# A change to a kernel

A Trainium2 kernel in Tile for eight cores. Each change is traced through the code before it is run; then its result is given, and at the end why.

## The inputs

From the reference program:

~~~python
D_MODEL = 1024
BATCH = 1
SEQ = 512
DEPTH = 2
CHUNK = 64
N_MIXERS = 2
N_A_LAYERS = (DEPTH + 1) // 2
N_B_LAYERS = DEPTH // 2
PLE_DIM = 256
FFN_HIDDEN = 2816
ML_HEADS = 4
ML_DQK = D_MODEL // 4
ML_DV = D_MODEL // 2
ML_INNER = ML_HEADS * ML_DV
ML_QK = ML_HEADS * ML_DQK
ML_CONV = 4
ML_IN_COLS = 2 * ML_QK + 2 * ML_INNER + 2 * ML_HEADS
GM_BLOCK = 128
GM_GROUPS = 8
GM_WIDTH = 2 * D_MODEL
GM_GDIM = GM_WIDTH // GM_GROUPS
DN_ALPHA = (2.0 * DEPTH) ** 0.25
DN_BETA = (8.0 * DEPTH) ** -0.25
LN_EPS = 1e-5
kernel_name = 'hybrid_mlstm_gmlp_macaron_deepnorm'
_drawn_inputs = setup_float32
def setup_float32(seed: int = 0) -> dict:
    key = jax.random.key(0)
    ks = jax.random.split(key, 32)
    nrm = lambda k, shape: jax.random.normal(k, shape, jnp.float32)
    D, F = D_MODEL, FFN_HIDDEN
    ml_b_in = 0.02 * nrm(ks[8], (N_A_LAYERS, ML_IN_COLS))
    ml_b_in = ml_b_in.at[:, -ML_HEADS:].add(jnp.linspace(3.0, 6.0, ML_HEADS, dtype=jnp.float32))
    return {
        'x': nrm(ks[0], (BATCH, SEQ, D)),
        'p': nrm(ks[1], (DEPTH, BATCH, SEQ, PLE_DIM)),
        'ln_g': 1.0 + 0.02 * nrm(ks[2], (DEPTH, 4, D)),
        'ln_b': 0.02 * nrm(ks[3], (DEPTH, 4, D)),
        'ffn1_wgu': nrm(ks[4], (DEPTH, D, 2 * F)) * D ** -0.5,
        'ffn1_wd': nrm(ks[5], (DEPTH, F, D)) * (F ** -0.5 * DN_BETA),
        'ffn2_wgu': nrm(ks[6], (DEPTH, D, 2 * F)) * D ** -0.5,
        'ffn2_wd': nrm(ks[7], (DEPTH, F, D)) * (F ** -0.5 * DN_BETA),
        'ml_w_in': nrm(ks[9], (N_A_LAYERS, D, ML_IN_COLS)) * D ** -0.5,
        'ml_b_in': ml_b_in,
        'ml_conv': nrm(ks[10], (N_A_LAYERS, ML_CONV, 2 * ML_QK)) * ML_CONV ** -0.5,
        'ml_norm_g': 1.0 + 0.02 * nrm(ks[11], (N_A_LAYERS, ML_INNER)),
        'ml_w_out': nrm(ks[12], (N_A_LAYERS, ML_INNER, D)) * (ML_INNER ** -0.5 * DN_BETA),
        'gm_w_in': nrm(ks[13], (N_B_LAYERS, D, 2 * GM_WIDTH)) * D ** -0.5,
        'gm_b_in': 0.02 * nrm(ks[14], (N_B_LAYERS, 2 * GM_WIDTH)),
        'gm_vn_g': 1.0 + 0.02 * nrm(ks[15], (N_B_LAYERS, GM_WIDTH)),
        'gm_vn_b': 0.02 * nrm(ks[16], (N_B_LAYERS, GM_WIDTH)),
        'gm_ws': nrm(ks[17], (N_B_LAYERS, GM_GROUPS, GM_BLOCK, GM_BLOCK)) * GM_BLOCK ** -0.5,
        'gm_bs': 1.0 + 0.02 * nrm(ks[18], (N_B_LAYERS, GM_GROUPS, GM_BLOCK)),
        'gm_w_out': nrm(ks[19], (N_B_LAYERS, GM_WIDTH, D)) * (GM_WIDTH ** -0.5 * DN_BETA),
        'ple_wp': nrm(ks[20], (DEPTH, PLE_DIM, D)) * (PLE_DIM ** -0.5 * DN_BETA),
        'ple_wg': nrm(ks[21], (DEPTH, D, D)) * D ** -0.5,
        'ple_bg': 0.02 * nrm(ks[22], (DEPTH, D)),
    }
def setup_float32(seed=0):
    import zlib
    import numpy as np
    out = dict(_drawn_inputs(seed))
    spreads = {}
    factors = {'ml_norm_g': 23.067,
     'gm_b_in': 7.543,
     'gm_vn_g': 37.043,
     'gm_vn_b': 39.154,
     'gm_bs': 34.094,
     'ple_bg': 24.51}
    for name, (base, spread) in spreads.items():
        noise = np.random.default_rng([zlib.crc32(name.encode()), seed]).standard_normal(out[name].shape)
        drawn = base * np.exp(spread * noise) if base else spread * noise
        out[name] = __import__('jax').numpy.asarray(drawn.astype(out[name].dtype))
    for name, factor in factors.items():
        out[name] = (out[name] * factor).astype(out[name].dtype)
    return out
def setup_inputs():
    return {k: jnp.asarray(v).astype(jnp.bfloat16) for k, v in setup_float32(0).items()}
~~~

## The kernel

This version passes the check below. Parts that the changes do not touch are left out, as marked.

~~~python
import heapq
import numpy as np
import concourse.bass as bass
from concourse import mybir
AF = mybir.ActivationFunctionType
OP = mybir.AluOpType
BF = mybir.dt.bfloat16
F32 = mybir.dt.float32
I32 = mybir.dt.int32
ET = mybir.EngineType
EIGHT = ("core_a", "core_b", "hbm")
D = 1024
FH = 2816
FS = 352
ALPHA = 4.0 ** 0.25
EPS = 1e-5
GROUP = [list(range(8))]
NQ = 4
J = 16
def input_shard_spec():
    return {
        "ffn1_wd": (None, EIGHT, None),
# ... lines 23 to 35 left out
    def __init__(self, gen, key, ready, n):
        self.gen, self.key, self.ready, self.n, self.end = gen, key, ready, n, ready
    def __lt__(self, other):
        return (self.ready, self.n) < (other.ready, other.n)
class Emitter:
    SEM = 0.13
    def __init__(self):
        self.now = 0.0
        self.free = {}
        self.heap = []
        self.n = 0
        self.cur = None
        self.fill = None
        self.idle = 0.0
        self.res = {"s": 3, "u": 3, "d": 1, "attn": 3, "dm": 2, "snd": 2}
    def take(self, tag):
        while not self.res[tag]:
            yield 0.05
        self.res[tag] -= 1
    def take_main(self, tag):
        while not self.res[tag]:
            self._jump()
        self.res[tag] -= 1
    def give(self, tag):
        self.res[tag] += 1
    def op(self, eng, dur):
        t0 = self.now if self.cur is None else self.cur.ready
        if eng == "PE":
            t0 = max(t0, self.now)
        end = max(self.free.get(eng, 0.0), t0) + dur
        self.free[eng] = end
        if eng == "PE":
            self.now = end
        if self.cur is not None:
            self.cur.end = max(self.cur.end, end)
        return end
    def start(self, gen, key=None, delay=0.0):
        self.n += 1
        heapq.heappush(self.heap, Chain(gen, key, self.now + self.SEM + delay, self.n))
# ... lines 75 to 77 left out
        ch.end = ch.ready
# ... lines 79 to 87 left out
    def tick(self):
        while self.heap and self.heap[0].ready <= self.now:
            self._step()
    def _jump(self):
        t = self.heap[0].ready
        if t > self.now:
            self.idle += t - self.now
            self.now = t
            if self.idle > 0.3 and self.fill:
                self.fill(self.idle)
                self.idle = 0.0
        self._step()
    def wait(self, key):
        self.idle = 0.0
        while any(h.key == key for h in self.heap):
            self._jump()
    def drain(self):
        while self.heap:
            self._jump()
def free_size(ap):
    n = 1
    for d in ap.shape[1:]:
        n *= d
    return n
class Modeled:
    def __init__(self, em, eng, real):
        self.em, self.eng, self.real = em, eng, real
    def __getattr__(self, name):
        f = getattr(self.real, name)
        if self.eng == "PE":
            def cost(o, a):
                return max(free_size(o) / 1950, 0.028) * (4 if len(a) > 1 and a[1].dtype == F32 else 1)
        elif self.eng == "ACT":
            def cost(o, a):
                return 0.1 + free_size(o) / 1200
        elif self.eng == "DVE":
            def cost(o, a):
                return 0.068 + free_size(o) / 960
        else:
            def cost(o, a):
                return 0.1 + free_size(o) / 500
        def call(*a, **k):
            o = k["out"] if "out" in k else a[0]
            self.em.op(self.eng, cost(o, a))
            return f(*a, **k)
        return call
def kernel(tc, ins, outs):
    nc = tc.nc
    V, S, T, G, SP = nc.vector, nc.scalar, nc.tensor, nc.gpsimd, nc.sync
    out = outs[0]
    ins = {k: v[tuple(slice(None) for _ in v.shape)] for k, v in ins.items()}
    em = Emitter()
    V, S, T, G = Modeled(em, "DVE", V), Modeled(em, "ACT", S), Modeled(em, "PE", T), Modeled(em, "Pool", G)
# ... lines 141 to 148 left out
    ):
        xT = [ap.tile([128, 8, 8, J], BF, name=f"xT{c}") for c in range(NQ)]
        rA = [ap.tile([128, 8, 8, J], BF, name=f"rA{c}") for c in range(NQ)]
        mst = [ap.tile([128, 8, 2], F32, name=f"mst{c}") for c in range(NQ)]
        gst = [ap.tile([128, 8, 2], F32, name=f"gst{c}") for c in range(NQ)]
        rP = [ap.tile([128, 8, J], BF, name=f"rP{c}") for c in range(NQ)]
        yo = ap.tile([128, 8, D], BF, name="yo")
# ... lines 156 to 158 left out
        ):
            sems = iter(cc.sems)
            def gather(dst, src, pattern):
                s = next(sems)
                inc = cc.remote_dma_broadcast_einops(dst, src, remote_sem=s, repeat=pattern)
                cc.wait_inc(s, inc, acquire=[dst])
            xin = [tp.tile([128, D], BF, name="xc")] + [yo[:, c, :] for c in range(1, NQ)]
            SP.dma_start(out=xin[0][:], in_=ins["x"][0][0:128, :])
            pid = nc.partition_id()
            head = pid // 2
            queue = []
            def wload(dst, src, paced=True):
                d = SP.dma_start(out=dst, in_=src)
                if paced and len(queue) >= 2:
                    tc.add_manual_dep(
                        d.ins, queue[-2].ins.name,
                        mybir.DependencyInfo(mybir.DependencyClass.Sync, mybir.DependencyReason.DATA),
                        reason="at most two weight loads ahead of an exchange")
                queue.append(d)
            kp = lambda a: a.rearrange("(k p) c -> p k c", p=128)
            def load_ffn(which, i, paced=True):
                wgu = wp.tile([128, 8, 2, FS], BF, name="wgu", bufs=2)
                src = ins[f"ffn{which}_wgu"][i]
                for kk in range(0, 8, 2):
                    rows = src[kk * 128:(kk + 2) * 128, :]
                    for gu in range(2):
                        wload(wgu[:, kk:kk + 2, gu, :], kp(rows[:, bass.ds(pid * FS + gu * FH, FS)]), paced)
                if not paced:
                    SP.dma_start(out=xin[1], in_=ins["x"][0][128:256, :])
                wd = wp.tile([128, 3, D], BF, name="wd", bufs=2)
                dsrc = ins[f"ffn{which}_wd"][i]
                for k in range(2):
                    wload(wd[:, k, :], dsrc[k * 128:(k + 1) * 128, :], paced)
                wload(wd[0:96, 2, :], dsrc[256:352, :], paced)
                return wgu, wd
            ffnw = {}
            ffnw[(1, 0)] = load_ffn(1, 0, paced=False)
            SP.dma_start(out=xin[2], in_=ins["x"][0][256:384, :])
            SP.dma_start(out=xin[3], in_=ins["x"][0][384:512, :])
            warm = cp.tile([1, 1], F32, name="warm")
            V.memset(warm[:], 0.0)
            S.activation(warm[:], warm[:], AF.Silu)
            xo_rows = cp.tile([64, D], BF, name="xo_rows")
            for c in range(NQ):
                nc.scalar.dma_start(out=xo_rows[c * J:(c + 1) * J, :], in_=ins["x"][0][bass.ds(pid * J + c * 128, J), :])
            rows1 = cp.tile([128, 128], BF, name="rows1")
            nc.scalar.dma_start(out=rows1[0:64, :], in_=ins["ln_g"].rearrange("i j (m p) -> (i j m) p", p=128))
            nc.scalar.dma_start(out=rows1[64:128, :], in_=ins["ln_b"].rearrange("i j (m p) -> (i j m) p", p=128))
            bin_ = ins["ml_b_in"][0]
            conv = ins["ml_conv"][0]
            rows2 = cp.tile([32, 128], BF, name="rows2")
            V.memset(rows2[:], 0.0)
            r1 = lambda a: a.rearrange("(m p) -> m p", p=128)
            for m in range(4):
                SP.dma_start(out=rows2[4 * m:4 * m + 4, :], in_=conv[0:4, bass.ds(head * 256 + (m // 2) * 1024 + (m % 2) * 128, 128)])
            SP.dma_start(out=rows2[16:18, :], in_=r1(ins["ml_norm_g"][0]))
            SP.dma_start(out=rows2[18:20, :], in_=r1(ins["gm_b_in"][0][bass.ds(pid * 256, 256)]))
            SP.dma_start(out=rows2[20:22, :], in_=r1(ins["gm_vn_g"][0]))
            SP.dma_start(out=rows2[22:24, :], in_=ins["ple_bg"])
            SP.dma_start(out=rows2[24:26, :], in_=r1(bin_[bass.ds(head * 256, 256)]))
            SP.dma_start(out=rows2[26:28, :], in_=r1(bin_[bass.ds(head * 256 + 1024, 256)]))
            SP.dma_start(out=rows2[28:30, :], in_=r1(bin_[bass.ds(pid * 256 + 4096, 256)]))
            wml = wp.tile([128, 8, 1026], BF, name="wml")
            msrc = ins["ml_w_in"][0]
            def mcol(dst, off):
                for kk in range(0, 8, 4):
                    wload(wml[:, kk:kk + 4, dst:dst + 256], kp(msrc[kk * 128:(kk + 4) * 128, bass.ds(off, 256)]), paced=False)
            mcol(0, head * 256)
            mlb = cp.tile([1, 258], BF, name="mlb")
            brow = lambda dst, off, n: SP.dma_start(out=mlb[:, dst:dst + n], in_=bin_[bass.ds(off, n)].unsqueeze(0))
            brow(0, pid * 256 + 2048, 256)
            brow(256, head + 6144, 1)
            brow(257, head + 6148, 1)
            mcol(256, head * 256 + 1024)
            with nc.allow_non_contiguous_dma(reason="two gate columns"):
                wload(wml[:, :, 1024:1025], kp(msrc[:, bass.ds(head + 6144, 1)]), paced=False)
                wload(wml[:, :, 1025:1026], kp(msrc[:, bass.ds(head + 6148, 1)]), paced=False)
            mcol(768, pid * 256 + 2048)
            mcol(512, pid * 256 + 4096)
            wmlo = wp.tile([128, 2, D], BF, name="wmlo")
            for k in range(2):
                wload(wmlo[:, k], ins["ml_w_out"][0][k * 128:(k + 1) * 128, :])
            ffnw[(2, 0)] = load_ffn(2, 0)
            def load_ple(i):
                wg = wp.tile([128, 8, 128], BF, name="wpg", bufs=2)
                wpp = wp.tile([128, 2, 128], BF, name="wpp", bufs=2)
                wload(wpp[:], kp(ins["ple_wp"][i]))
                wload(wg[:], kp(ins["ple_wg"][i]))
                return wg, wpp
            pin = []
            for i in range(2):
                t = cp.tile([128, NQ, 256], BF, name=f"pin{i}")
                wload(t[:], ins["p"][i, 0].rearrange("(c p) f -> p c f", p=128))
                pin.append(t)
            plew = [load_ple(0), load_ple(1)]
            gmv_row = cp.tile([1, 256], BF, name="gmv_row")
            SP.dma_start(out=gmv_row[:], in_=ins["gm_b_in"][0][bass.ds(pid * 256 + 2048, 256)].unsqueeze(0))
            ws_sb = cp.tile([128, 128], BF, name="ws_sb")
            SP.dma_start(out=ws_sb[:], in_=ins["gm_ws"][0, 0])
            bs_row = cp.tile([1, 128], BF, name="bs_row")
            SP.dma_start(out=bs_row[:], in_=ins["gm_bs"][0])
            vb_row = cp.tile([1, 256], BF, name="vb_row")
            SP.dma_start(out=vb_row[:], in_=ins["gm_vn_b"][0:1, :])
            btm = cp.tile([64, 256], BF, name="btm")
            for q in range(4):
                SP.dma_start(out=btm[q * J:(q + 1) * J, :], in_=ins["ln_b"][1, 3, q * 256:(q + 1) * 256].unsqueeze(0).to_broadcast([J, 256]))
            def load_gm():
                wgm = wp.tile([128, 8, 512], BF, name="wml")
                gsrc = ins["gm_w_in"][0]
                for uv in (1, 0):
                    for kk in range(0, 8, 4):
                        wload(wgm[:, kk:kk + 4, uv * 256:(uv + 1) * 256], kp(gsrc[kk * 128:(kk + 4) * 128, bass.ds(pid * 256 + uv * 2048, 256)]))
                wgmo = wp.tile([128, 2, D], BF, name="wmlo")
                for k in range(2):
                    wload(wgmo[:, k], ins["gm_w_out"][0][k * 128:(k + 1) * 128, :])
                return wgm, wgmo
            gmw = []
            ones = cp.tile([128, 128], BF, name="ones")
            V.memset(ones[:], 1.0)
            ident = cp.tile([128, 128], BF, name="ident")
            V.memset(ident[:], 1.0)
            G.affine_select(out=ident[:], in_=ident[:], pattern=[[-1, 128]], compare_op=OP.is_equal, fill=0.0, base=0, channel_multiplier=1)
            onesD = cp.tile([128, 128], BF, name="onesD")
            V.memset(onesD[:], 1.0 / D)
            onesf = cp.tile([128, 128], F32, name="onesf")
            V.memset(onesf[:], 1.0)
            zcol = cp.tile([128, 1], F32, name="zcol")
            V.memset(zcol[:], 0.0)
            triu = cp.tile([128, 128], F32, name="triu")
            V.memset(triu[:], 1.0)
            G.affine_select(out=triu[:], in_=triu[:], pattern=[[1, 128]], compare_op=OP.is_ge, fill=0.0, base=0, channel_multiplier=-1)
            big = cp.tile([128, 128], F32, name="big")
            V.memset(big[:], 0.0)
            G.affine_select(out=big[:], in_=big[:], pattern=[[1, 128]], compare_op=OP.is_ge, fill=1e30, base=0, channel_multiplier=-1)
            identf = cp.tile([128, 128], F32, name="identf")
            V.tensor_copy(identf[:], ident[:])
            def spin(n):
                t = pS.tile([128, 128], F32, name="s")
                for _ in range(n):
                    nc.tensor.matmul(t[:], ones[:], ones[:], start=True, stop=True)
            def fill(dt):
                if em.res["s"]:
                    spin(int(dt * 0.7 / 0.066))
            em.fill = fill
            x0 = [tp.tile([128, D], BF, name="xc")[:]] + [yo[:, NQ + c, :] for c in range(1, NQ)]
            x0 = [t.rearrange("p (m t) -> p m t", m=8) for t in x0]
            def load_x(c):
                em.take_main("s")
                em.take_main("s")
                t = [pS.tile([128, 4, 128], BF, name="s") for _ in range(2)]
                for m in range(8):
                    T.transpose(t[m // 4][:, m % 4], xin[c][:, m * 128:(m + 1) * 128], ident[:])
                em.tick()
                V.tensor_copy(x0[c][:, 0:4], t[0][:])
                if c:
                    S.copy(x0[c][:, 4:8], t[1][:])
                else:
                    V.tensor_copy(x0[c][:, 4:8], t[1][:])
                em.give("s")
                em.give("s")
            marks = {}
            xown = [None] * NQ
            xsend = [None] * NQ
            lnc = cp.tile([128, 128], F32, name="lnc")
            vec = cp.tile([128, 32], F32, name="vec")
            zg = cp.tile([128, 2], F32, name="zg")
            bgh = cp.tile([128, 2], F32, name="bgh")
            mhalf = cp.tile([128, 1], F32, name="mhalf")
            V.memset(mhalf[:], -0.5)
            zbh = cp.tile([128, 2], F32, name="zbh")
            dsel = cp.tile([128, J], F32, name="dsel")
            V.tensor_reduce(dsel[:], identf[:].rearrange("p (q j) -> p j q", j=J), mybir.AxisListType.X, OP.add)
            V.tensor_scalar(dsel[:], dsel[:], 9.0 / 64, None, OP.mult)
            xpad = [cp.tile([128, 4, 144], BF, name=f"xpad{q}") for q in range(2)]
            cd = cp.tile([128, 16, 128], BF, name="cd")
            pT = []
            pp = {}
            gmr = cp.tile([128, 2, 128], F32, name="gmr")
            wsT = cp.tile([128, 128], BF, name="wsT")
            def setup_own():
                yield from em.take("s")
                t = pS.tile([128, 8, 64], BF, name="s")
                for m in range(8):
                    T.transpose(t[:, m], xo_rows[:, m * 128:(m + 1) * 128], ident[0:64, 0:64])
                yield
                for c in range(NQ):
                    xo = tp.tile([128, 8, J], F32, name=f"xo{c}")
                    V.tensor_copy(xo[:], t[:, :, c * J:(c + 1) * J])
                    xown[c] = xo
                em.give("s")
                yield from em.take("s")
                t = pS.tile([128, 128], BF, name="s")
                T.transpose(t[:], rows1[:], ident[:])
                yield
                V.tensor_scalar(lnc[:, 0:64], t[:, 0:64], 0.375, None, OP.mult)
                V.tensor_copy(lnc[:, 64:128], t[:, 64:128])
                em.give("s")
            def setup_vec():
                yield from em.take("s")
                t = pS.tile([128, 32], BF, name="s")
                T.transpose(t[:], rows2[:], ident[0:32, 0:32])
                yield
                V.tensor_copy(vec[:], t[:])
                em.give("s")
                V.tensor_scalar(zg[:], vec[:, 16:18], 0.5 * 512 ** 0.5, None, OP.mult)
                V.tensor_scalar(vec[:, 20:22], vec[:, 20:22], 2048 ** 0.5, None, OP.mult)
                V.tensor_scalar(bgh[:], vec[:, 22:24], 0.5, None, OP.mult)
                V.tensor_scalar(zbh[:], vec[:, 28:30], 0.5, None, OP.mult)
                em.start(setup_conv(), key="conv")
            def setup_conv():
                for k in range(16):
                    E = G if k % 3 == 2 else V
                    E.tensor_scalar(cd[:, k], ident[:], vec[:, k:k + 1], None, OP.mult)
                    yield 0.2
            def setup_gm():
                for t in xpad:
                    G.memset(t[:], 0.0)
                yield from em.take("s")
                t = pS.tile([128, 128], BF, name="s")
# ... lines 378 to 384 left out
                t = pS.tile([1, 128], F32, name="s")
                T.matmul(t[:], ones[:, 0:1], wsT[:], start=True, stop=True)
                yield
                w1 = cp.tile([1, 128], F32, name="w1")
                V.tensor_copy(w1[:], t[:])
                em.give("s")
                vbf = cp.tile([1, 256], F32, name="vbf")
                V.tensor_copy(vbf[:], vb_row[:])
                bsf = cp.tile([1, 128], F32, name="bsf")
# ... lines 394 to 396 left out
                t = pS.tile([128, 2, 128], F32, name="s")
# ... lines 398 to 403 left out
            def setup_ple(i):
                pT = cp.tile([128, 2, 512], BF, name="pT")
                for c in range(NQ):
                    yield from em.take("s")
                    ps = pS.tile([128, 2, 128], BF, name="s")
# ... lines 409 to 415 left out
                ps = pS.tile([128, 512], F32, name="s")
# ... lines 417 to 419 left out
                t = cp.tile([128, 512], F32, name=f"pp{i}")
# ... lines 421 to 423 left out
            def rsqrt(va, w):
                sd = tp.tile([128, w], F32, name=f"sd{w}", bufs=4)
                V.tensor_scalar(sd[:].bitcast(I32), va.bitcast(I32), -0.5, 1597463007.0, OP.mult, OP.add)
                yield
                q = tp.tile([128, w], F32, name=f"rq{w}", bufs=4)
# ... lines 429 to 432 left out
                r = tp.tile([128, w], F32, name=f"rr{w}", bufs=4)
# ... lines 434 to 438 left out
            def ln(c, i, j, z, zs):
                yield from em.take("s")
                st = pS.tile([128, 2, J], F32, name="s")
# ... lines 442 to 444 left out
                va = tp.tile([128, J], F32, name="va", bufs=4)
                S.activation(va[:], st[:, 0], AF.Square)
                mu = st[:, 0].unsqueeze(1).to_broadcast([128, 8, J])
                if i == 1 and j == 3:
                    return (yield from ln_last(c, z, st, va, mu))
                yield
                V.scalar_tensor_tensor(va[:], st[:, 1], EPS, va[:], OP.add, OP.subtract)
                y = tp.tile([128, 8, J], F32, name="y", bufs=4)
                yield
                V.tensor_scalar(va[:], va[:], EPS, None, OP.max)
                V.tensor_tensor(y[:], z[:], mu, OP.subtract)
                em.give("s")
                col = (i * 4 + j) * 8
                g = lnc[:, col:col + 8].unsqueeze(2).to_broadcast([128, 8, J])
                b = lnc[:, 64 + col:64 + col + 8].unsqueeze(2).to_broadcast([128, 8, J])
                t_y = em.cur.end
                em.cur.end = em.cur.ready + 0.08
                yield
                done = []
                em.start(scale_y(y, g, done), delay=t_y - em.cur.ready)
                rs = yield from rsqrt(va[:], J)
                while not done:
                    yield 0.05
                V.tensor_tensor(y[:], y[:], rs[:].unsqueeze(1).to_broadcast([128, 8, J]), OP.mult)
                yield
                xs = tp.tile([128, 8, J], BF, name=f"xs{c}")
                V.tensor_tensor(xs[:], y[:], b, OP.add)
                xsend[c] = xs
                xn = tp.tile([128, 8, J], F32, name=f"xo{c}")
                G.tensor_tensor(xn[:], y[:], b, OP.add)
                xown[c] = xn
            def scale_y(y, g, done):
                yield
                G.tensor_tensor(y[:], y[:], g, OP.mult)
                done.append(1)
            def ln_last(c, z, st, va, mu):
                y = tp.tile([128, 8, J], F32, name="y", bufs=4)
                V.tensor_tensor(y[:], z[:], mu, OP.subtract)
                yield
                col = (4 + 3) * 8
                g = lnc[:, col:col + 8].unsqueeze(2).to_broadcast([128, 8, J])
                V.scalar_tensor_tensor(va[:], st[:, 1], EPS, va[:], OP.add, OP.subtract)
                em.give("s")
                yg = xpad[c % 2][:, :, 0:128].rearrange("p q (h f) -> p q h f", h=2)[:, :, :, 0:J]
                V.tensor_tensor(yg, y[:].rearrange("p (q h) j -> p q h j", q=4), g.rearrange("p (q h) j -> p q h j", q=4), OP.mult)
                yield
                rsd = tp.tile([128, 1], F32, name="rsd", bufs=4)
                junk = tp.tile([128, J], F32, name="rsj")
                V.scalar_tensor_tensor(junk[:], va[:], EPS, dsel[:], OP.max, OP.mult, accum_out=rsd[:])
                yield from em.take("s")
                ps = pS.tile([64, 2, 128], F32, name="s")
                xp = xpad[c % 2][:].rearrange("p q e -> p (q e)")
                for h in range(2):
                    for q in range(4):
                        u = (2 * q + h) * 64
                        T.matmul(ps[:, h], xp[:, u:u + 64], ident[:], start=q == 0, stop=q == 3)
                G.tensor_tensor(rsd[0:64], rsd[0:64], mhalf[0:64], OP.pow)
                yield 0.1
                return rsd, ps
            def zstats(z):
                zs = tp.tile([128, 8, 2, J], BF, name="zs", bufs=4)
                S.activation(zs[:, :, 1, :], z[:], AF.Square)
                V.tensor_copy(zs[:, :, 0, :], z[:])
                return zs
            def spread(c):
                gather(xT[c][:].rearrange("p r m j -> p r (m j)"), xsend[c][:].rearrange("p m j -> p (m j)"), "R p f -> S p R f")
            def reduce_ln(c, i, j, scale, pd):
                yield from em.take("snd")
                snd = tp.tile([128, 2, 8, 4, J], BF, name="snd", bufs=2)
                V.tensor_copy(snd[:, 0].rearrange("p s m j -> p m s j"), pd[0][:])
                S.copy(snd[:, 1].rearrange("p s m j -> p m s j"), pd[1][:])
                em.give("d")
                s = next(sems)
                inc = cc.remote_dma_broadcast_einops(
                    rA[c][:].rearrange("p r (q m) j -> p r q (m j)", q=2), snd[:].rearrange("p q r m j -> p q r (m j)"),
                    remote_sem=s, rearrange="R p q S f -> S p R q f")
                cc.wait_inc(s, inc, acquire=[rA[c][:]])
                em.give("snd")
                ax = tp.tile([128, 8, J], F32, name="ax", bufs=4)
                G.tensor_scalar(ax[:], xown[c][:], ALPHA, None, OP.mult)
                yield 1.6
                yield from em.take("s")
                ps = pS.tile([128, 8, J], F32, name="s")
# ... lines 528 to 530 left out
                z = tp.tile([128, 8, J], F32, name="z", bufs=4)
                h = V.scalar_tensor_tensor(z[:], ps[:], scale, ax[:], OP.mult, OP.add)
                if (c, i, j) == (3, 1, 2):
                    marks["z"] = h
                em.give("s")
                yield
# ... lines 537 to 539 left out
            def chain(c, i, j, scale, pd):
                yield from reduce_ln(c, i, j, scale, pd)
                spread(c)
                yield 1.5
            def chain_ple(c, i, pd, scale):
# ... lines 545 to 550 left out
                ps = pS.tile([128, 128], F32, name="s")
                for k in range(8):
                    T.matmul(ps[:].rearrange("p (r j) -> p r j", r=8), wg[:, k, :], xk(c, k), start=k == 0, stop=k == 7)
                yield
                th = tp.tile([128, 128], F32, name="pth", bufs=4)
                S.activation(th[:], ps[:], AF.Tanh, scale=0.5, bias=bgh[:, i:i + 1])
                em.give("s")
                yield
                gp = tp.tile([128, 8, J], BF, name="pgp", bufs=4)
                while i not in pp:
                    yield 0.1
                V.scalar_tensor_tensor(gp[:].rearrange("p r j -> p (r j)"), th[:], 1.0, pp[i][:, c * 128:(c + 1) * 128], OP.add, OP.mult)
                yield
                s = next(sems)
                inc = cc.remote_dma_broadcast_einops(rP[c][:], gp[:], remote_sem=s, rearrange="R p S f -> S p R f")
                cc.wait_inc(s, inc, acquire=[rP[c][:]])
                yield 0.8
                z = tp.tile([128, 8, J], F32, name="z", bufs=4)
                yield
                h = V.scalar_tensor_tensor(z[:], xown[c][:], ALPHA, rP[c][:], OP.mult, OP.add)
                if (c, i) == (3, 1):
                    marks["p"] = h
                yield
                zs = zstats(z)
                yield
                fin = yield from ln(c, i, 3, z, zs)
                if i == 0:
                    spread(c)
                    yield 1.5
                else:
                    rsd, ps = fin
                    ys = tp.tile([64, 256], BF, name="ys")
                    V.scalar_tensor_tensor(ys[:], ps[:].rearrange("p h f -> p (h f)"), rsd[0:64], btm[:], OP.mult, OP.add)
                    em.give("s")
                    dst = yo[0:64, 2 * c:2 * c + 2, :].rearrange("p a (b f) -> p (a b) f", f=256)
                    gather(dst, ys[:], "R p f -> S p R f")
                    yield 1.0
                    after = {0: "z", 1: "p"}.get(c)
                    while after and after not in marks:
                        yield 0.2
                    for q in range(4):
                        d = (nc.scalar if c == 3 and q % 2 else SP).dma_start(out=out[0][c * 128:(c + 1) * 128, q * 256:(q + 1) * 256].rearrange("(r j) f -> j r f", j=J), in_=dst[q * J:(q + 1) * J])
                        if after and q == 0:
                            tc.add_manual_dep(
                                d.ins, marks[after].ins.name,
                                mybir.DependencyInfo(mybir.DependencyClass.Sync, mybir.DependencyReason.DATA),
                                reason="the last quarter's exchanges come first")
            def down(w, hid, ksz, c):
                em.take_main("d")
                pd = [pD.tile([128, 4, 8, J], F32, name=f"d{q}") for q in range(2)]
                for k, sz in enumerate(ksz):
                    em.wait(("h", c, k))
                    for m in range(8):
                        T.matmul(pd[m // 4][:, m % 4].rearrange("p r j -> p (r j)"), w[0:sz, k, m * 128:(m + 1) * 128], hid[0:sz, k, :], start=k == 0 and m % 4 == 0, stop=k == len(ksz) - 1 and m % 4 == 3)
                    em.tick()
                return pd
            def xk(c, k, first=False):
                if first:
                    return x0[c][:, k, :]
                return xT[c][:, :, k, :]
            def ffn(c, w, first, outer=False, mid=None, tanh=False):
                wgu, wd = w
                hid = tp.tile([128, 3, 128], BF, name="hid", bufs=3)
                def act(ps, mt, sz):
                    sg = tp.tile([128, 128], BF, name="sg", bufs=3)
                    if tanh:
                        th = tp.tile([128, 128], F32, name="fth", bufs=3)
                        S.activation(th[0:sz], ps[0:sz, 0], AF.Tanh, scale=0.5)
                        yield
                        V.scalar_tensor_tensor(sg[0:sz], th[0:sz], 1.0, ps[0:sz, 0], OP.add, OP.mult)
                    else:
                        S.activation(sg[0:sz], ps[0:sz, 0], AF.Silu)
                    yield
                    V.tensor_tensor(hid[0:sz, mt, :], sg[0:sz], ps[0:sz, 1], OP.mult)
                    em.give("u")
                tiles = list(enumerate((128, 128, 96)))
                if outer:
                    pss = []
                    for _ in tiles:
                        em.take_main("u")
                        pss.append(pU.tile([128, 2, 128], F32, name="u"))
                    for kk in range(0, 8, 2):
                        for mt, sz in tiles:
                            for gu in range(2):
                                for k in (kk, kk + 1):
                                    T.matmul(pss[mt][0:sz, gu], wgu[:, k, gu, mt * 128:mt * 128 + sz], xk(c, k, first), start=k == 0 and gu == 0, stop=k == 7 and gu == 1)
                        em.tick()
                    for mt, sz in tiles:
                        em.start(act(pss[mt], mt, sz), key=("h", c, mt))
                else:
                    for mt, sz in tiles:
                        em.take_main("u")
                        ps = pU.tile([128, 2, 128], F32, name="u")
                        for gu in range(2):
                            o = ps[0:sz, gu]
                            for k in range(8):
                                T.matmul(o if first else o.rearrange("p (r j) -> p r j", r=8), wgu[:, k, gu, mt * 128:mt * 128 + sz], xk(c, k, first), start=k == 0, stop=k == 7)
                            em.tick()
                        em.start(act(ps, mt, sz), key=("h", c, mt))
# ... lines 650 to 652 left out
            qk = ap.tile([128, 4, 3 + 512], BF, name="qk")
            G.memset(qk[:, :, 0:3], 0.0)
            qkT = ap.tile([128, 4, 512], BF, name="qkT")
            vml = ap.tile([128, NQ, 257], BF, name="vml")
            V.memset(vml[:, :, 256:257], 1.0)
            acol = ap.tile([128, NQ], F32, name="acol")
            carry = {}
            convd = set()
            def token_runs(c):
                t = tp.tile([128, 8, 128], BF, name="xc")
                V.tensor_copy(t[:].rearrange("p m (r j) -> p m r j", r=8), xT[c][:].rearrange("p r m j -> p m r j"))
                return t
            def ml_gates(c, gt, box):
                f, ig = gt[:, 1:2], gt[:, 0:1]
                tiny = lambda n, w=1: tp.tile([128, w], F32, name=n, bufs=4)
# ... lines 668 to 698 left out
                nb = tp.tile([128, 2, 128], F32, name="nb")
                V.tensor_scalar(nb[:, 0], lf[:].to_broadcast([128, 128]), -1.0, None, OP.mult)
                V.tensor_copy(nb[:, 1], ig.to_broadcast([128, 128]))
                yield from em.take("s")
                gp = pS.tile([128, 132], F32, name="s")
# ... lines 704 to 706 left out
                T.matmul(gp[:, 0:128], nb[:, 0], triu[:], start=True, stop=False)
                T.matmul(gp[:, 0:128], nb[:, 1], identf[:], start=False, stop=True)
                F = tp.tile([128, 2], F32, name="gF")
                yield
                V.tensor_copy(F[:], gp[:, 128:130])
                V.tensor_tensor(acol[:, c:c + 1], ig, F[:, 0:1], OP.subtract)
                yield
                while c and c - 1 not in carry:
                    yield 0.1
                Mb = tp.tile([128, 128], F32, name="Mb")
                if c:
# ... lines 718 to 721 left out
                    yield
                V.tensor_tensor_scan(Mb[:], zcol[:].to_broadcast([128, 128]), gp[:, 0:128], m0[:] if c else 0.0, OP.add, OP.max)
                em.give("s")
                carry[c] = Mb[:, 127:128], F[:, 1:2]
                yield
                Mm = tp.tile([128, 128], F32, name="Mm")
                V.tensor_tensor(Mm[:], Mb[:], big[:], OP.add)
                junk = tp.tile([128, 128], F32, name="junk", bufs=1)
                ec = tiny("ec")
                V.scalar_tensor_tensor(junk[:], Mb[:], 1.0, identf[:], OP.mult, OP.mult, accum_out=ec[:])
                yield
                V.tensor_tensor(ec[:], ec[:], F[:, 0:1], OP.add)
                yield from em.take("dm")
                dm = tp.tile([128, NQ, 128], F32, name="dm", bufs=2)
                for s in range(c + 1):
                    S.activation(dm[:, s], Mm[:] if s == c else Mb[:], AF.Exp, bias=acol[:, s:s + 1], scale=-1.0)
                S.activation(ec[:], ec[:], AF.Exp, scale=-1.0)
                yield
                box.update(dm=dm, em=ec)
            def ml_proj(c, box):
                xc = token_runs(c)
                def qk_act(ps, q0):
                    for m in (q0, q0 + 1):
                        S.activation(qk[:, m, 3 + c * 128:3 + c * 128 + 128], ps[:, m - q0], AF.Identity, bias=vec[:, 24 + m:25 + m])
                    em.give("u")
                    yield
                def proj_qk(q0):
                    em.take_main("u")
                    ps = pU.tile([128, 2, 128], F32, name="u")
                    for m in (q0, q0 + 1):
                        for k in range(8):
                            T.matmul(ps[:, m - q0].rearrange("p (r j) -> p r j", r=8), wml[:, k, m * 128:(m + 1) * 128], xk(c, k), start=k == 0, stop=k == 7)
                        em.tick()
                    em.start(qk_act(ps, q0), key=("h", c))
                def conv_act(ps, q0, cc_):
                    th = tp.tile([128, 2, 128], F32, name="cth")
                    S.activation(th[:], ps[:], AF.Tanh, scale=0.5)
                    yield
                    V.scalar_tensor_tensor(qkT[:, q0:q0 + 2, cc_ * 128:(cc_ + 1) * 128], th[:], 1.0, ps[:], OP.add, OP.mult)
                    em.give("u")
                    yield
                    convd.add((c, q0))
                def conv_pe(q0):
                    em.take_main("u")
                    ps = pU.tile([128, 2, 128], F32, name="u")
                    for m in (q0, q0 + 1):
                        for t in range(4):
                            T.matmul(ps[:, m - q0], cd[:, 4 * m + t], qk[:, m, t + c * 128:t + c * 128 + 128], start=t == 0, stop=t == 3)
                    em.tick()
                    em.start(conv_act(ps, q0, c), key=("cv", c))
                em.wait("vec")
                def z_act(ps):
                    th = tp.tile([128, 2, 128], BF, name="zth")
                    for m in range(2):
                        S.activation(th[:, m], ps[:, m], AF.Tanh, scale=0.5, bias=zbh[:, m:m + 1])
                    em.give("u")
                    yield
                    for m in range(2):
                        V.tensor_scalar(gz[:, m], th[:, m], 1.0, zg[:, m:m + 1], OP.add, OP.mult)
                proj_qk(0)
                em.take_main("u")
                ps = pU.tile([128, 258], F32, name="u")
# ... lines 784 to 787 left out
                gt = tp.tile([128, 2], F32, name="gt")
# ... lines 789 to 793 left out
                gz = tp.tile([128, 2, 128], BF, name="gz", bufs=4)
                em.take_main("u")
                ps = pU.tile([128, 2, 128], F32, name="u")
# ... lines 797 to 806 left out
            def ml_attn(c, box, i, j):
# ... lines 808 to 811 left out
                ps = pS.tile([128, NQ, 128], F32, name="s")
# ... lines 813 to 817 left out
                pt = tp.tile([128, NQ, 128], BF, name="pt", bufs=3)
# ... lines 819 to 823 left out
                num = pU.tile([128, 257], F32, name="u")
# ... lines 825 to 827 left out
                tiny = lambda n, w=1: tp.tile([128, w], F32, name=n, bufs=4)
                rc, s2 = tiny("rc"), tiny("s2", 2)
                jk = tp.tile([128, 256], F32, name="jk", bufs=1)
                nums = tp.tile([128, 256], F32, name="nums", bufs=3)
# ... lines 832 to 843 left out
                sm = tiny("sm", 2)
                V.tensor_tensor(sm[:].unsqueeze(1), mst[c][:, bass.ds(head * 2, 1), :], mst[c][:, bass.ds(head * 2 + 1, 1), :], OP.add)
                yield
                va = tiny("mva")
# ... lines 848 to 858 left out
                hn = tp.tile([128, 256], BF, name="hn", bufs=3)
# ... lines 860 to 863 left out
                tps = pS.tile([128, 2, 128], BF, name="s")
# ... lines 865 to 867 left out
                hid = tp.tile([128, 2, 128], BF, name="mhid", bufs=3)
# ... lines 869 to 872 left out
                pd = [pD.tile([128, 4, 8, J], F32, name=f"d{q}") for q in range(2)]
                for k in range(2):
                    for m in range(8):
                        T.matmul(pd[m // 4][:, m % 4].rearrange("p r j -> p (r j)"), wmlo[:, k, m * 128:(m + 1) * 128], hid[:, k, :], start=k == 0 and m % 4 == 0, stop=k == 1 and m % 4 == 3)
                yield
                em.give("attn")
                yield from chain(c, i, j, 1.0, pd)
            def gm_proj(c, box):
                wgm = gmw[0]
                xc = token_runs(c)
                stt = tp.tile([128, 2], F32, name="gms")
                uT = tp.tile([128, 2, 128], BF, name="uT", bufs=4)
                em.take_main("u")
                ups = pU.tile([128, 2, 128], F32, name="u")
                def u_part(m):
                    for k in range(8):
                        T.matmul(ups[:, m].rearrange("p (r j) -> p r j", r=8), wgm[:, k, m * 128:(m + 1) * 128], xk(c, k), start=k == 0, stop=k == 7)
                    em.tick()
                u_part(0)
                em.take_main("u")
                ps = pU.tile([128, 256], F32, name="u")
# ... lines 894 to 897 left out
                v = tp.tile([128, 256], F32, name="gv", bufs=4)
# ... lines 899 to 901 left out
                jk = tp.tile([128, 256], F32, name="jk", bufs=1)
# ... lines 903 to 908 left out
            def gm_mix(c, box, i, j):
# ... lines 910 to 912 left out
                sm = tp.tile([128, 2], F32, name="gsm", bufs=3)
                V.tensor_reduce(sm[:], gst[c][:].rearrange("p r f -> p f r"), mybir.AxisListType.X, OP.add)
                yield
                va = tp.tile([128, 1], F32, name="gva", bufs=3)
# ... lines 917 to 925 left out
                vh = tp.tile([128, 256], BF, name="vh", bufs=3)
# ... lines 927 to 929 left out
                ps = pS.tile([128, 2, 128], F32, name="s")
                for m in range(2):
                    T.matmul(ps[:, m], vh[:, m * 128:(m + 1) * 128], wsT[:], start=True, stop=True)
                yield
                gs = tp.tile([128, 2, 128], F32, name="gs", bufs=3)
                hid = tp.tile([128, 2, 128], BF, name="mhid", bufs=3)
                for m in range(2):
                    V.scalar_tensor_tensor(gs[:, m], ps[:, m], vec[:, 20 + m:21 + m], gmr[:, m], OP.mult, OP.add)
                em.give("s")
                yield
                V.tensor_tensor(hid[:], gs[:], uT[:], OP.mult)
                yield
                yield from em.take("d")
                pd = [pD.tile([128, 4, 8, J], F32, name=f"d{q}") for q in range(2)]
                for k in range(2):
                    for m in range(8):
                        T.matmul(pd[m // 4][:, m % 4].rearrange("p r j -> p (r j)"), wgmo[:, k, m * 128:(m + 1) * 128], hid[:, k, :], start=k == 0 and m % 4 == 0, stop=k == 1 and m % 4 == 3)
                yield
                yield from chain(c, i, j, 1.0, pd)
            table = [AF.Silu]
            def preload(f):
                table[0] = f
                S.activation(warm[:], warm[:], f)
            def run(stage, c):
                i, what = divmod(stage, 3)
                if what == 0:
                    if stage == 0 and c == 0:
                        em.start(setup_own(), key="own", delay=3.0)
                    half = table[0] != AF.Silu
                    pd = ffn(c, ffnw[(1, i)], i == 0, tanh=half, outer=i == 0 and c == 0, mid=(lambda: load_x(c + 1)) if i == 0 and c + 1 < NQ else None)
                    if stage == 0 and c == 0:
                        em.wait("own")
                    em.start(chain(c, i, 0, 0.25 if half else 0.5, pd), key=c)
                    if c == 2:
                        preload(AF.Gelu if i else AF.Exp)
                    if stage == 0 and c == 1:
                        em.start(setup_vec(), key="vec", delay=1.0)
                    if stage == 0 and c == 3:
                        ffnw[(1, 1)] = load_ffn(1, 1)
                elif stage == 1:
                    box = {}
                    ml_proj(c, box)
                    em.start(ml_attn(c, box, i, 1), key=c)
                    if c == 3:
                        em.start(late_loads(), delay=3.0)
                elif stage == 4:
                    box = {}
                    gm_proj(c, box)
                    if c == 3:
                        preload(AF.Silu)
                    em.start(gm_mix(c, box, i, 1), key=c)
                else:
                    half = table[0] != AF.Silu
                    pd = ffn(c, ffnw[(2, i)], False, tanh=half)
                    em.start(chain_ple(c, i, pd, 0.25 if half else 0.5), key=c)
                    if i == 0 and c == 3:
                        preload(AF.Silu)
                        ffnw[(2, 1)] = load_ffn(2, 1)
                        em.start(setup_ple(1))
            def late_loads():
                em.start(setup_ple(0))
                while done[3] < 2 or any(h.key == 3 for h in em.heap):
                    yield 0.5
                gmw.extend(load_gm())
                em.start(setup_gm(), key="gm", delay=4.0)
            def ready(c):
                st = done[c]
                if st >= 6 or any(h.key == c for h in em.heap):
                    return False
                if st < 2 and c and done[c - 1] <= st:
                    return False
                if st == 4 and (not gmw or any(h.key == "gm" for h in em.heap)):
                    return False
                return (1 + st % 3 // 2, st // 3) in ffnw if st % 3 != 1 else True
            done = [0] * NQ
            spin(25)
            load_x(0)
            spin(15)
# ... lines 1008 to 1018 left out
~~~

## The check

Each version is built for the chip and then run in the instruction-level simulator with its race detector on. The run must end, and the outputs must be finite and agree with the reference within bounds. A version can fail by a data race, a semaphore race, a deadlock, NaN or inf, wrong values, a read of memory that it has not written, or a refusal by the build. The simulator fills memory that was never written with NaN and refuses most reads of bytes that still belong to an earlier tile. Tile gives a tile its slot at its first write; tiles of one tag take their slots in the order in which the code first writes them, while other ready work may be reordered; a deadlock over slots is found when the kernel is built. The race detector takes semaphore waits and drains, with what follows from them, as order. Queue order serves between TensorE's matmuls and transposes, except in the row-tile case below; on another engine it does not order a compute instruction's write after an earlier compute instruction's read, whatever the distance. It also counts as data races, when nothing orders them, two engines on one PSUM bank and 32-partition quadrant, reads included; two matmuls from different row tiles of one tiling mode into one bank and quadrant; and two Pool instructions in which different Q7 cores both read or both write the same 16 partitions, the cores being counted from each operand's start partition. A wait on an engine's compute instruction covers its earlier compute instructions. Most reads of SBUF or PSUM bytes last written under another tensor's name are refused, padding included.

## Change 1, to the kernel above

~~~diff
--- before.py
+++ after.py
@@ -260,8 +260,6 @@
             vb_row = cp.tile([1, 256], BF, name="vb_row")
             SP.dma_start(out=vb_row[:], in_=ins["gm_vn_b"][0:1, :])
             btm = cp.tile([64, 256], BF, name="btm")
-            for q in range(4):
-                SP.dma_start(out=btm[q * J:(q + 1) * J, :], in_=ins["ln_b"][1, 3, q * 256:(q + 1) * 256].unsqueeze(0).to_broadcast([J, 256]))
             def load_gm():
                 wgm = wp.tile([128, 8, 512], BF, name="wml")
                 gsrc = ins["gm_w_in"][0]
@@ -327,9 +325,9 @@
             V.memset(mhalf[:], -0.5)
             zbh = cp.tile([128, 2], F32, name="zbh")
             dsel = cp.tile([128, J], F32, name="dsel")
-            V.tensor_reduce(dsel[:], identf[:].rearrange("p (q j) -> p j q", j=J), mybir.AxisListType.X, OP.add)
+            V.tensor_reduce(dsel[:], identf[:, 0:64].rearrange("p (j q) -> p j q", q=4), mybir.AxisListType.X, OP.add)
             V.tensor_scalar(dsel[:], dsel[:], 9.0 / 64, None, OP.mult)
-            xpad = [cp.tile([128, 4, 144], BF, name=f"xpad{q}") for q in range(2)]
+            xpad = [cp.tile([128, 4, 129], BF, name=f"xpad{q}") for q in range(2)]
             cd = cp.tile([128, 16, 128], BF, name="cd")
             pT = []
             pp = {}
@@ -485,7 +483,7 @@
                 g = lnc[:, col:col + 8].unsqueeze(2).to_broadcast([128, 8, J])
                 V.scalar_tensor_tensor(va[:], st[:, 1], EPS, va[:], OP.add, OP.subtract)
                 em.give("s")
-                yg = xpad[c % 2][:, :, 0:128].rearrange("p q (h f) -> p q h f", h=2)[:, :, :, 0:J]
+                yg = xpad[c % 2][:, :, 0:128].rearrange("p q (h j x) -> p q h j x", h=2, x=4)[:, :, :, :, 0]
                 V.tensor_tensor(yg, y[:].rearrange("p (q h) j -> p q h j", q=4), g.rearrange("p (q h) j -> p q h j", q=4), OP.mult)
                 yield
                 rsd = tp.tile([128, 1], F32, name="rsd", bufs=4)
@@ -588,13 +586,12 @@
                     after = {0: "z", 1: "p"}.get(c)
                     while after and after not in marks:
                         yield 0.2
-                    for q in range(4):
-                        d = (nc.scalar if c == 3 and q % 2 else SP).dma_start(out=out[0][c * 128:(c + 1) * 128, q * 256:(q + 1) * 256].rearrange("(r j) f -> j r f", j=J), in_=dst[q * J:(q + 1) * J])
-                        if after and q == 0:
-                            tc.add_manual_dep(
-                                d.ins, marks[after].ins.name,
-                                mybir.DependencyInfo(mybir.DependencyClass.Sync, mybir.DependencyReason.DATA),
-                                reason="the last quarter's exchanges come first")
+                    d = SP.dma_start(out=out[0][c * 128:(c + 1) * 128, :].rearrange("(r j) (q f) -> (j q) r f", j=J, q=4), in_=dst)
+                    if after:
+                        tc.add_manual_dep(
+                            d.ins, marks[after].ins.name,
+                            mybir.DependencyInfo(mybir.DependencyClass.Sync, mybir.DependencyReason.DATA),
+                            reason="the last quarter's exchanges come first")
             def down(w, hid, ksz, c):
                 em.take_main("d")
                 pd = [pD.tile([128, 4, 8, J], F32, name=f"d{q}") for q in range(2)]
@@ -966,6 +963,8 @@
                         em.start(setup_vec(), key="vec", delay=1.0)
                     if stage == 0 and c == 3:
                         ffnw[(1, 1)] = load_ffn(1, 1)
+                        for t in range(J):
+                            SP.dma_start(out=btm[4 * t:4 * t + 4, :], in_=ins["ln_b"][1, 3].rearrange("(q f) -> q f", q=4))
                 elif stage == 1:
                     box = {}
                     ml_proj(c, box)
~~~

### Trace

1. The hunks, in order.
 - Setup: the four `btm` loads go. The tile `btm` [64, 256] BF stays declared.
 - `dsel`: the reduce now reads `identf[:, 0:64]` grouped `(j q)` with q=4.
 - `xpad`: the row length goes from 144 to 129, in two buffers.
 - `ln_last`: `yg` becomes a step-4 view of `xpad`.
 - `chain_ple` tail: four output DMAs become one on SP, with `(j q)` as leading dim. The manual dep now hangs on that single DMA.
 - `run`: after `load_ffn(1, 1)`, sixteen SP DMAs fill `btm`, four rows each.

2. Does every row of `btm` get written before its read, and with the right bias? The loop writes `btm[4 * t:4 * t + 4, :]` for t = 0..15.
 - t=0 fills rows 0..3, t=7 fills 28..31, t=15 fills 60..63, so all 64 rows are covered once.
 - The source `ins["ln_b"][1, 3]` has 1024 elements. The old code sliced it to 1024, and `rows1[0:64]` takes the matching `ln_g` as 64 rows of 128, so it is unsharded. As `(q f) -> q f` it is [4, 256], so row 4t+q holds features q*256..q*256+255.
 - The trip with `stage == 0 and c == 3` comes once. The only reader is the `ys` instruction in the `else` of `if i == 0`, reached at stage 5 of a quarter.
 - `ready` keeps a quarter at its stage until `ffnw` has `(1, 1)`, for st = 3. That key is set just ahead of this loop, in the same call of `run`. The writes are therefore traced ahead of the read under the same tile name, and Tile supplies the waits for the DMAs. Closed.

3. Could these SP DMAs jam the queue? They are traced behind the `load_ffn(1, 1)` loads, whose `wgu` and `wd` slots (bufs=2) await the release of `ffnw[(1, 0)]`. Its last readers are the matmuls of `ffn` for c=3 at stage 0, traced by `pd = ffn(...)` before the load. Those matmuls need `wgu`, `wd` and x, all loaded earlier on SP, and nothing from `btm`. The direct `SP.dma_start` calls do not append to `queue`, so the pacing index `queue[-2]` is unchanged. No cycle appears.

4. Is the window arithmetic right after the pitch change? The matmul reads `xp[:, u:u + 64]` with `u = (2 * q + h) * 64` over the flattened 4*129 = 516 elements. `yg` writes at q*129 + h*64 + 4j. Relative to u = q*128 + h*64 that is offset q + 4j.
 - q=0, h=0: u=0, data at 0, 4, ..., 60.
 - q=1, h=0: u=128, data at 129, ..., 189, offsets 1..61.
 - q=2, h=1: u=320, data at 322, ..., 382, offsets 2..62.
 - q=3, h=1: u=448, data at 451, ..., 511, offsets 3..63; the window ends at 512, below 516.

5. Does a neighbour's data leak into a window? For q=3, h=0 the window is 384..447. The block before it, q=2, h=1, ends at 382. The block after, q=3, h=1, starts at 451. For q=1, h=1 (192..255), block (1,0) ends at 189 and block (2,0) begins at 258. Each window holds only its own 16 values and zeros. The zeros come from `G.memset(t[:], 0.0)` in `setup_gm`, which covers the full new tile; quarters c and c+2 rewrite the same positions, so the zeros stay. `ready` holds stage 4 until key "gm" is gone, before any `ln_last`. Summing over q puts token j, group q on PSUM row 4j+q without overlap.

6. Is the `yg` operand legal? `[:, :, 0:128]` splits as 2*16*4 and index 0 drops x, giving [128, 4, 2, 16], equal to the views of `y` and `g`. Steps are 129, 64, 4, all within a partition. An odd pitch gives 2-byte-aligned starts, which the Trainium skill's SBUF page allows for bf16. The matmul slices start at multiples of 64. Legal.

7. Does `dsel` pick the matching variance? `identf[:, 0:64]` viewed as [128, 16, 4] and reduced along the last axis gives `dsel[p, j]` = 1 when p//4 == j for p < 64, else 0. The output [128, 16] fits. Row 4j+q therefore takes `va[:, j]`. Partitions 64..127 accumulate 0 into `rsd`, and a power of -0.5 there would be infinite. But `G.tensor_tensor(rsd[0:64], rsd[0:64], mhalf[0:64], OP.pow)` stops at 64, and `ys` reads only `rsd[0:64]`. In rows 0..63 the value is at least EPS*9/64, so positive. No inf.

8. Does `ys` agree in all its parts? Row 4j+q has `ps` columns h*128+p, which are features q*256 + h*128 + p since m = 2q+h. `btm` row 4j+q holds bias q*256+f, and `rsd` is of token j. All three use the new row order.

9. Does the single output DMA undo that order? After the gather, `dst[4j+q, r, f]` is token r*16+j, feature q*256+f. The DRAM view `(r j) (q f) -> (j q) r f` has j step 1024 and q step 256; 1024 = 4*256, so the pair merges exactly into step 256, count 64. The view is [64, 8, 256], as is `dst`.
 - Row 0: token r*16, features 0..255.
 - Row 30 (j=7, q=2): offset 7680 = 7*1024 + 512.
 - Row 63: offset 16128 = 15*1024 + 768.
 Each destination element is named once and the last dim is contiguous. The leading partition dim is 64 and later SBUF steps stay in the row, as the Trainium skill's DMA page demands.

10. What ordering went with the removed DMAs? The wait on the gather, `cc.wait_inc(s, inc, acquire=[dst])`, remains and covers all of `dst`. The manual dep formerly sat on q=0 only and now covers the whole transfer. The loop `while after and after not in marks` ensures the mark is traced first, so the wait points backward. Quarter 3 loses its `nc.scalar` issues, which carried no ordering for anyone else. No semaphore from `cc.sems` is added or dropped.

11. Parts of `chain_ple`, `ffn` and `setup_gm` are left out, but the lines deciding these places are printed. The riskiest new access is the window read of `xpad` at pitch 129; the formula q + 4j ≤ 63 with `u = (2 * q + h) * 64` closes it. The zero `rsd` rows are closed by the `[0:64]` bounds, and the late `btm` fill by its trace order ahead of `ys`. No fault was found, so the forecast is that the version passes.

Verdict before the run: it passes the check (chance of passing: 94 in 100).

### Result

The version passed the check.

## Why change 1 passed

A near version read memory that it had not written, or went out of bounds:

~~~text
concourse.bass_interp.WorkerFailure: Worker process crashed during simulation: 1 (exit code 1), 2 (exit code 1), 3 (exit code 1), 4 (exit code 1), 5 (exit code 1), 6 (exit code 1), 7 (exit code 1), 8 (exit code 1)
Worker 1 raised ValueError: btm_241: access pattern [[1024, 16], [1, 1024]] at element offset 0, with 2-byte elements, spans bytes [0, 2048) of each partition, counted from the tensor's first byte there, but the tensor's bytes there are [0, 512). On trn2 a run past the end does not wrap into the next partition: it lands on whatever is allocated after the tensor in the same one. Keep the access inside the tensor, or allocate one tensor that covers the whole range
[cut]
~~~

From that version to this one:

~~~diff
--- before.py
+++ after.py
@@ -261,5 +261,4 @@
             SP.dma_start(out=vb_row[:], in_=ins["gm_vn_b"][0:1, :])
             btm = cp.tile([64, 256], BF, name="btm")
-            SP.dma_start(out=btm[:].rearrange("(j q) f -> j q f", q=4), in_=ins["ln_b"][1, 3].rearrange("(q f) -> q f", q=4).unsqueeze(0).to_broadcast([J, 4, 256]))
             def load_gm():
                 wgm = wp.tile([128, 8, 512], BF, name="wml")
@@ -965,4 +964,6 @@
                     if stage == 0 and c == 3:
                         ffnw[(1, 1)] = load_ffn(1, 1)
+                        for t in range(J):
+                            SP.dma_start(out=btm[4 * t:4 * t + 4, :], in_=ins["ln_b"][1, 3].rearrange("(q f) -> q f", q=4))
                 elif stage == 1:
                     box = {}
~~~

The place where it could most easily break is the refill of `btm` in the new row order 4j+q, with 64 rows of 256 bf16, 512 bytes each. The near version used one DMA whose destination was `btm[:].rearrange("(j q) f -> j q f", q=4)`. That view puts j in front and steps q across partitions in a later dim. q and f merge, so the message shows `[[1024, 16], [1, 1024]]`: 1024 elements, 2048 bytes, in each partition against 512 owned.

The deciding rule is in the Trainium skill's DMA rules and in the message: an SBUF operand takes its partition from dim 0 only, and later steps stay in that partition's row.

The passing lines `for t in range(J):` with `btm[4 * t:4 * t + 4, :]` make dim 0 the four rows and dim 1 the 256 elements. Sixteen such DMAs cover rows 0 to 63, row 4t+q taking features q*256 to q*256+255. They are traced at `stage == 0 and c == 3`, before the only reader, `ys`, at stage 5.

The output DMA merges j and q on the DRAM side alone; its SBUF side is `dst` with 64 plain rows. `xpad` at pitch 129 gives window offsets q+4j, at most 63, so rows agree throughout.

The trace in hindsight. The forecast was right. Steps 2, 4, 8 and 9 decided it: row coverage, window offsets, agreement of the three operands, and the output order; their numbers recount correctly. Step 2 proved that all 64 rows of `btm` are written but did not test the destination's partition dim, the point where the near version broke; step 9 applied that rule to the output DMA only. Step 5 leans on `_step`, partly left out, for how long the "gm" key stays in the heap. The result settles, for the simulator, the odd pitch of 129, the zero `rsd` rows and the single output DMA. Nothing here was run on a chip.

To carry over. When DMAs into SBUF are regrouped so that rows interleave, check that each SBUF side walks partitions in dim 0 only and that its later dims stay inside one row's bytes; do the regrouping on the DRAM side or in separate DMAs.
